# A change to a kernel

A Trainium2 kernel in raw Bass. Each change is traced through the code before it is run; then its result is given, and at the end why.

## The inputs

From the reference program:

~~~python
D_MODEL = 1024
BATCH = 1
SEQ = 512
DEPTH = 1
D_A = 512
HEAD_DIM_A = 128
N_HEADS_A = D_A // HEAD_DIM_A
CHUNK_A = 64
N_HEADS_B = 8
HEAD_DIM_B = 64
D_B = N_HEADS_B * HEAD_DIM_B
IDX_HEADS = 8
IDX_DIM = 64
TOPK_MAX = 256
Q_BLOCK = 128
N_BUCKETS = 32
MAX_DISTANCE = 128
ALPHA = (2 * DEPTH) ** 0.25
BETA = (8 * DEPTH) ** -0.25
LN_EPS = 1e-5
RMS_EPS = 1e-6
SPLITS = [D_A, D_A, D_A, D_A, D_B, D_B, D_B, D_B, IDX_HEADS * IDX_DIM, IDX_DIM, IDX_HEADS, D_MODEL, D_MODEL]
N_IN = sum(SPLITS)
kernel_name = "hgrn2_dsa_gated_hybrid_deepnorm"
_drawn_inputs = setup_inputs
def setup_inputs(seed: int = 0) -> dict:
    key = jax.random.key(seed)
    ks = jax.random.split(key, 12)
    f32 = jnp.float32
    x = jax.random.normal(ks[0], (BATCH, SEQ, D_MODEL), f32)
    w_in = jax.random.normal(ks[1], (DEPTH, D_MODEL, N_IN), f32) * D_MODEL ** -0.5
    b_in = jax.random.normal(ks[2], (DEPTH, N_IN), f32) * 0.02
    w_up_a = jax.random.normal(ks[3], (DEPTH, D_A, D_MODEL), f32) * (D_A ** -0.5) * BETA
    w_up_b = jax.random.normal(ks[4], (DEPTH, D_B, D_MODEL), f32) * (D_B ** -0.5) * BETA
    w_out = jax.random.normal(ks[5], (DEPTH, D_MODEL, D_MODEL), f32) * (D_MODEL ** -0.5) * BETA
    lb_logits = jax.random.normal(ks[6], (DEPTH, D_A), f32) * 0.5
    norm_a_g = 1.0 + 0.02 * jax.random.normal(ks[7], (DEPTH, D_A), f32)
    rel_bias = jax.random.normal(ks[8], (N_BUCKETS, N_HEADS_B), f32) * 0.5
    ln_g = 1.0 + 0.02 * jax.random.normal(ks[9], (DEPTH, D_MODEL), f32)
    ln_b = 0.02 * jax.random.normal(ks[10], (DEPTH, D_MODEL), f32)
    return {"x": x, "w_in": w_in, "b_in": b_in, "w_up_a": w_up_a, "w_up_b": w_up_b, "w_out": w_out,
            "lb_logits": lb_logits, "norm_a_g": norm_a_g, "rel_bias": rel_bias, "ln_g": ln_g, "ln_b": ln_b}
def setup_inputs(seed=0):
    import zlib
    import numpy as np
    out = dict(_drawn_inputs(seed))
    spreads = {}
    factors = {'b_in': 8.0,
     'w_up_b': 2.876,
     'norm_a_g': 8.0,
     'rel_bias': 8.0,
     'ln_g': 2.845,
     'ln_b': 2.92}
    for name, (base, spread) in spreads.items():
        noise = np.random.default_rng([zlib.crc32(name.encode()), seed]).standard_normal(out[name].shape)
        drawn = base * np.exp(spread * noise) if base else spread * noise
        out[name] = __import__('jax').numpy.asarray(drawn.astype(out[name].dtype))
    for name, factor in factors.items():
        out[name] = (out[name] * factor).astype(out[name].dtype)
    return out
~~~

## The kernel

This version passes the check below. Parts that the changes do not touch are left out, as marked.

~~~python
from contextlib import ExitStack
import numpy as np
import concourse.bass as bass
from concourse import mybir
F32 = mybir.dt.float32
F32R = mybir.dt.float32r
I32 = mybir.dt.int32
ALU = mybir.AluOpType
ACT = mybir.ActivationFunctionType
P = 128
D_MODEL, SEQ, DEPTH = 1024, 512, 1
D_A = D_B = 512
HEADS_A, HEADS_B, HEADS_I = 4, 8, 8
TOPK = min(256, SEQ // 4)
BUCKETS, MAX_DISTANCE = 32, 128
ALPHA = (2 * DEPTH) ** 0.25
LN_EPS, RMS_EPS = 1e-5, 1e-6
KT = D_MODEL // P
TB = SEQ // P
UW = 256
QSCALE = 64 ** -0.5
WSCALE = HEADS_I ** -0.5
NEG = -1e30
TAKEN = -3e38
F_FLOOR = -40.0
SEG = 64
NSEG = SEQ // SEG
LEVELS = (64, 32, 16, 8, 4, 2, 1)
UNITS = ["kiwi", "qi0", "qi1", "zb0", "zb1", "za0", "za1", "qb0", "kb0", "vb0", "qb1", "kb1", "vb1",
         "ia0", "ia1", "fa0", "qa0", "fa1", "qa1", "ga0", "ga1", "ga2", "ga3",
         "gb0", "gb1", "up0", "gb2", "up1", "gb3", "up2", "up3"]
NMAIN = len(UNITS)
NOUT = 4
NU = NMAIN + NOUT
COLUMNS = {"qa": 0, "fa": 512, "ia": 1024, "za": 1536, "qb": 2048, "kb": 2560, "vb": 3072, "zb": 3584,
           "qi": 4096, "ki": 4608, "wi": 4672, "ga": 4680, "gb": 5704}
WKI = 64 + HEADS_I
NPROJ = [sum(not n.startswith("up") for n in UNITS[:u]) for u in range(NMAIN + 1)]
DOTS = [(b, h) for b in range(1, TB) for h in range(HEADS_I)]
ITEMS = [(b, 4 * g + h) for g in range(2) for b in range(TB) for h in range(4)]
GROUPS = [(g, b) for g in range(2) for b in range(TB)]
QK0 = len(DOTS)
TREE0 = QK0 + len(ITEMS)
N_CONSTS = 6
T5W = SEQ + P
TREE = [("diag", 0), ("diag", 1), ("lv", 0), ("128", 0), ("256", 0), ("256", 1),
        ("lv", 1), ("lv", 2), ("lv", 3), ("lv", 4), ("lv", 5), ("lv", 6)]
NTREE = len(TREE)
Q_DOTS = 4 * 3
Q_ITEM = [39 + i if i < 16 else 55 + 2 * (i - 16) // 3 for i in range(len(ITEMS))]
Q_GROUP = [Q_ITEM[4 * n + 3] + 3 for n in range(len(GROUPS))]
Q_TREE = (73, 83)
Q_MERGE = 4 * UNITS.index("gb0")
TURNS = sorted([(q + 1, 0, i) for i, q in enumerate(Q_ITEM)] + [(q, 1, n) for n, q in enumerate(Q_GROUP)])
TURNS = [t[1:] for t in TURNS]
ROUNDS = TOPK // 8
def topk_rounds():
    plan = {}
    for b, first, per in ((1, 17, 2), (2, 25, 2), (3, 33, 1.5)):
        for r in range(ROUNDS):
            plan.setdefault(first + int(r / per), []).append((b, r))
    return plan
def lvl_item(pair, lv):
    return TREE0 + NTREE * pair + TREE.index(("lv", lv))
def hybrid_kernel(nc, x_t, x_tok, w_units, w_kiwi, b_cols, b_ia, b_vb, lb_cols, g_cols, rel_bias,
                  ln_g, ln_b, one_hot, ident, causal, tree_masks, out):
    with ExitStack() as ctx:
        def sb(name, shape, dt=F32, stack=ctx):
            return stack.enter_context(nc.sbuf_tensor(name, shape, dt))
        def sem(name):
            return ctx.enter_context(nc.semaphore(name))
        x_hi, x_lo = (sb(n, [P, KT, SEQ], F32R) for n in ("x_hi", "x_lo"))
        w_raw = sb("w_raw", [P, 2, KT * UW])
        w_hi, w_lo = (sb(n, [P, 2, KT, UW], F32R) for n in ("w_hi", "w_lo"))
# ... lines 75 to 78 left out
        bias = sb("bias", [P, 2 * NMAIN])
        bias_q = sb("bias_q", [P, 2 * NMAIN])
        bias_ia, bias_vb = sb("bias_ia", [P, D_A]), sb("bias_vb", [P, D_B])
        w_idx = sb("w_idx", [P, TB, HEADS_I])
        lb = sb("lb", [P, 7, HEADS_A])
        g_a = sb("g_a", [P, HEADS_A])
        eps = sb("eps", [P, 2])
        best8 = sb("best8", [P, 8])
        nmax = sb("nmax", [P, 2])
        prob_sum, prob_rcp = sb("prob_sum", [P, 2, 4]), sb("prob_rcp", [P, 2, 4])
        stats, aggr, rstd = sb("stats", [P, TB, 2, 6]), sb("aggr", [P, TB, 2]), sb("rstd", [P, TB, 2])
        z_a = sb("z_a", [P, HEADS_A, SEQ])
        z_b = sb("z_b", [P, HEADS_B // 2, SEQ])
        U1 = 78 * 1024 + 512
        with ExitStack() as s:
            q_idx = sb("q_idx", [P, 4, SEQ], stack=s)
            k_idx = sb("k_idx", [P, SEQ], stack=s)
            score = {b: sb(f"score{b}", [P, (b + 1) * P], stack=s) for b in range(1, TB)}
            relus = sb("relus", [P, 2, SEQ], stack=s)
            q_b, k_b = sb("q_b", [P, 4, SEQ], stack=s), sb("k_b", [P, 4, SEQ], stack=s)
            v_b = sb("v_b", [P, TB, D_B], stack=s)
            t5 = sb("t5", [P, HEADS_B, SEQ], stack=s)
            pen = {b: sb(f"pen{b}", [P, (b + 1) * P], stack=s) for b in range(1, TB)}
            logit = sb("logit", [P, 2, SEQ], stack=s)
            prob = sb("prob", [P, 2, SEQ], stack=s)
            prob_t = sb("prob_t", [P, 2, SEQ], stack=s)
            o_tok = sb("o_tok", [P, 2, 4 * 64], stack=s)
        with ExitStack() as s:
            cum = sb("cum", [P, HEADS_A, SEQ], stack=s)
# ... lines 108 to 136 left out
            ln_gb = sb("ln_gb", [P, 2, D_MODEL], stack=s)
            x_res = sb("x_res", [P, TB, D_MODEL], stack=s)
        ps = [ctx.enter_context(nc.psum_tensor(f"bank{i}", [P, 512], F32)) for i in range(8)]
        proj_bank, log_bank, turn_bank, out_bank = ps[0:2], ps[2:4], ps[4:6], ps[6:8]
        up_bank = log_bank + turn_bank
        y_bank = [out_bank + proj_bank, log_bank + turn_bank]
        t5_rep = nc.dram_tensor("t5_rep", [P, HEADS_B, T5W], F32).ap()
        x_in = [sem(f"x_in{k}") for k in range(KT)]
        w_in = [[sem(f"w_in{j}_{a}") for a in range(2)] for j in range(2)]
        early_in, k_twice = sem("early_in"), sem("k_twice")
        consts_in, table_in, rep_out, t5_in = sem("consts_in"), sem("table_in"), sem("rep_out"), sem("t5_in")
        ln_in = sem("ln_in")
        res_in = [sem(f"res_in{t}") for t in range(TB)]
        y_out = sem("y_out")
        table_full, table_done = sem("table_full"), sem("table_done")
        pool_set, bias_q_done = sem("pool_set"), sem("bias_q_done")
        lb_step, lb_exp, lb_log, dve_step = (sem(n) for n in ("lb_step", "lb_exp", "lb_log", "dve_step"))
        x_hi_done, x_lo_done = sem("x_hi_done"), sem("x_lo_done")
        hi_done, lo_done = sem("hi_done"), sem("lo_done")
        part_done = sem("part_done")
        proj_out = [sem(f"proj_out{j}") for j in range(2)]
        log_full, log_out = sem("log_full"), [sem(f"log_out{j}") for j in range(2)]
# ... lines 159 to 162 left out
        w_idx_done, relu_used, pen_done, topk_step = sem("w_idx_done"), sem("relu_used"), sem("pen_done"), sem("topk_step")
# ... lines 164 to 176 left out
        def unit_width(u):
            return WKI if u < NMAIN and UNITS[u] == "kiwi" else UW
        def raw(u):
            w = unit_width(u)
            return w_raw[:, u % 2, 0:KT * w].rearrange("p (k n) -> p k n", k=KT)
        def split_target(u, over_x, ring):
            if NMAIN <= u < NMAIN + 2:
                c = (u - NMAIN) * UW
                return over_x[:, :, c:c + UW]
            return ring[:, u % 2, :, 0:unit_width(u)]
        def wait_split_target(eng, u):
            gb3, up2, up3 = (UNITS.index(n) for n in ("gb3", "up2", "up3"))
            last = {NMAIN: gb3, NMAIN + 1: gb3, NMAIN + 2: up2, NMAIN + 3: up3}.get(u, u - 2)
            if last >= 0:
                eng.wait_ge(part_done, 2 * last + (2 if last else 1))
        def wait_proj_out(eng, name, i):
            eng.wait_ge(proj_out[i], NPROJ[UNITS.index(name)] + 1)
        def wait_log_out(eng, idx):
            eng.wait_ge(log_out[idx % 2], idx // 2 + 1)
        def wait_turn_out(eng, idx):
            eng.wait_ge(turn_out[idx % 2], idx // 2 + 1)
        def item_turn(i):
            return TURNS.index((0, i))
        def group_turn(n):
            return TURNS.index((1, n))
        def wait_tree_out(eng, p):
            wait_log_out(eng, TREE0 + NTREE * (p + 1) - 2)
            wait_log_out(eng, TREE0 + NTREE * (p + 1) - 1)
        def wait_lvl_multiplied(eng, p, lv):
            eng.wait_ge(log_full, TREE0 + NTREE * p + TREE.index(("lv", lv)) + 1)
        def items_at(q):
            return [i for i in range(len(ITEMS)) if Q_ITEM[i] == q]
        def groups_at(q):
            return [n for n in range(len(GROUPS)) if Q_GROUP[n] == q]
        def rows(h):
            return slice(64 * (h % 2), 64 * (h % 2) + 64)
        def queries(b):
            return slice(b * P, b * P + P)
        def tree_at(q):
            return [(p, n) for p in range(2) for n in range(NTREE) if Q_TREE[p] + n // 2 == q]
        def flat(ap):
            return ap.rearrange("p a t -> p (a t)")
        def groups(tile, h):
            return tile.rearrange("p (n w) -> p n w", w=2 * h)
        def strided(base, dims):
            return bass.AP(base.tensor, base.offset, [list(base.ap[0])] + dims)
        def att_blocks(a, h=None):
            step = SEQ + P
            if h is None:
                return strided(att[:, a, 0, 0:P], [[step, TB], [1, P]])
            return strided(att[:, a, 0, h:P], [[step, TB], [2 * h, 64 // h], [1, h]])
        def z_part(n):
            return (z_b if n < 4 else z_a)[:, n % 4, :]
        def wait_dist(eng, p, lv):
            if lv % 2:
                eng.wait_ge(dist_dve, 3 * p + lv // 2 + 1)
            else:
                eng.wait_ge(dist_pool, 4 * p + lv // 2 + 1)
        def part_out_at(q):
            u, i = (q // 4 - 1, 1) if q % 4 == 0 else (q // 4, 0)
            if u < 0 or q % 2 or not UNITS[u][2:].isdigit():
                return None
            return UNITS[u][:2], 2 * int(UNITS[u][2]) + i
        def merged_at(q):
            part = part_out_at(q)
            return part[1] if part and part[0] == "up" else None
        def level_distance(engine, p, lv):
            h = LEVELS[lv]
            c = groups(flat(cum[:, 2 * p:2 * p + 2, :]), h)
            return engine.tensor_tensor(groups(dec[:, lv % 2, :], h), c,
                                        c[:, :, h - 1:h].broadcast_to([P, 2 * SEQ // (2 * h), 2 * h]), ALU.subtract)
# ... lines 248 to 281 left out
        def _(pe):
            def split_product(dst, a_hi, a_lo, b_hi, b_lo, first, last):
                nc.tensor.matmul(dst, a_hi, b_hi, start=first, stop=False)
                nc.tensor.matmul(dst, a_hi, b_lo, start=False, stop=False)
                return nc.tensor.matmul(dst, a_lo, b_hi, start=False, stop=last)
            def wait_piece(u, k):
                if k % 2 == 0:
                    pe.wait_ge(lo_done, 4 * u + k // 2 + 1)
                if u == 0:
                    pe.wait_ge(x_lo_done, k + 1)
            def wait_bank(u, i):
                if NPROJ[u]:
                    pe.wait_ge(proj_out[i], NPROJ[u])
            def quarter_f(u, i, j):
                if j == 0:
                    wait_bank(u, i)
                c = slice(i * P, min(i * P + P, unit_width(u)))
                for k in range(4 * j, 4 * j + 4):
                    if i == 0:
                        wait_piece(u, k)
                    mm = split_product(proj_bank[i][0:c.stop - c.start, :], w_hi[:, u % 2, k, c], w_lo[:, u % 2, k, c],
                                       x_hi[:, k, :], x_lo[:, k, :], k == 0, k == KT - 1)
                if j == 1:
                    mm.then_inc(part_done, 1)
            def quarter_t(u, i, j):
                if j == 0:
                    wait_bank(u, i)
                tk = queries(2 * i + j)
                for k in range(KT):
                    if i == 0 and j == 0:
                        wait_piece(u, k)
                    mm = split_product(proj_bank[i][:, j * UW:(j + 1) * UW], x_hi[:, k, tk], x_lo[:, k, tk],
                                       w_hi[:, u % 2, k, :], w_lo[:, u % 2, k, :], k == 0, k == KT - 1)
                if j == 1:
                    mm.then_inc(part_done, 1)
            def turn_wi():
                wait_proj_out(pe, "kiwi", 0)
                pe.wait_ge(early_in, 32)
                for t in range(TB):
                    mm = nc.tensor.transpose(proj_bank[1][:, t * HEADS_I:(t + 1) * HEADS_I], k_idx[64:WKI, queries(t)],
                                             id_sb[64:WKI, 64:WKI])
                mm.then_inc(part_done, 1)
            def quarter_up(u, i, j):
                fill = 2 * (2 * int(UNITS[u][2]) + i) + j
                if fill < 2:
                    wait_log_out(pe, TREE0 + 2 * NTREE - 2 + fill)
                    pe.wait_ge(o_hi_done, 2 * (j + 1))
                    pe.wait_ge(o_lo_done, 2 * (j + 1))
                elif fill < 4:
                    wait_turn_out(pe, len(TURNS) + HEADS_A - 4 + fill)
                else:
                    pe.wait_ge(up_out[fill % 4], fill // 4)
                c = slice(i * P, i * P + P)
                for k in range(4 * j, 4 * j + 4):
                    if i == 0:
                        wait_piece(u, k)
                    mm = split_product(up_bank[fill % 4][:], w_hi[:, u % 2, k, c], w_lo[:, u % 2, k, c],
                                       o_hi[:, k, :], o_lo[:, k, :], k % 4 == 0, k % 4 == 3)
                if j == 1:
                    mm.then_inc(part_done, 1)
            def log_slot(idx):
                if idx >= 2:
                    wait_log_out(pe, idx - 2)
                return log_bank[idx % 2]
            def dots(i):
                b, h = DOTS[i]
                dst = log_slot(i)
                if i == 0:
                    for name in ("qi0", "qi1"):
                        wait_proj_out(pe, name, 0)
                        wait_proj_out(pe, name, 1)
                    pe.wait_ge(k_twice, 1)
                n = (b + 1) * P
                nc.tensor.matmul(dst[:, 0:n], q_idx[rows(h), h // 2, queries(b)], k_idx[rows(h), 0:n],
                                 start=True, stop=True).then_inc(log_full, 1)
            def scores(i):
                b, h = ITEMS[i]
                dst = log_slot(QK0 + i)
                if b == 0 and h % 2 == 0:
                    wait_proj_out(pe, f"qb{h // 4}", h // 2 % 2)
                    wait_proj_out(pe, f"kb{h // 4}", h // 2 % 2)
                n = (b + 1) * P
                nc.tensor.matmul(dst[:, 0:n], q_b[rows(h), h // 2, queries(b)], k_b[rows(h), h // 2, 0:n],
                                 start=True, stop=True).then_inc(log_full, 1)
            def turn_probs(i):
                b, h = ITEMS[i]
                n = item_turn(i)
                pe.wait_ge(exp_done, i + 1)
                if n >= 2:
                    wait_turn_out(pe, n - 2)
                for c in range(b + 1):
                    mm = nc.tensor.transpose(turn_bank[n % 2][:, queries(c)], prob[:, i % 2, queries(c)], id_sb[:])
                mm.then_inc(turn_full, 1)
            def attend(i):
                b, h = ITEMS[i]
                n = i // 4
                wait_turn_out(pe, item_turn(i))
                if b == 0 and h % 4 == 0:
                    wait_proj_out(pe, f"vb{h // 4}", 0)
                    wait_proj_out(pe, f"vb{h // 4}", 1)
                if h % 4 == 0 and n >= 2:
                    pe.wait_ge(out_out[n % 2], n // 2)
                for c in range(b + 1):
                    mm = nc.tensor.matmul(out_bank[n % 2][:, h % 4 * 64:h % 4 * 64 + 64], prob_t[:, i % 2, queries(c)],
                                          v_b[:, c, h * 64:h * 64 + 64], start=(c == 0), stop=(c == b),
                                          skip_group_check=True)
                mm.then_inc(pv_done, 1)
            def turn_group(n):
                m = group_turn(n)
                pe.wait_ge(out_out[n % 2], n // 2 + 1)
                wait_turn_out(pe, m - 2)
                for c in range(2):
                    mm = nc.tensor.transpose(turn_bank[m % 2][:, queries(c)], o_tok[:, n % 2, queries(c)], id_sb[:])
                mm.then_inc(turn_full, 1)
            def tree(p, n):
                kind, m = TREE[n]
# ... lines 398 to 425 left out
                else:
                    pe.wait_ge(far_done, 6 * p + 6)
                    for t in range(2):
                        mm = nc.tensor.matmul(dst[:, t * 256:t * 256 + 256], far[:, 2, m, queries(t)],
                                              far[:, 3, m, :], start=True, stop=True)
                mm.then_inc(log_full, 1)
            def recur(h):
                bank = out_bank[h % 2]
                pe.wait_ge(out_out[h % 2], len(GROUPS) // 2 + h // 2)
                wait_tree_out(pe, h // 2)
                if h == 0:
                    wait_proj_out(pe, "ia1", 0)
                    wait_proj_out(pe, "ia1", 1)
                for s in range(TB):
                    mm = nc.tensor.matmul(bank[:, s * P:SEQ], v_a[:, s, queries(h)], att[:, h % 2, s, s * P:SEQ],
                                          start=(s == 0), stop=(s == TB - 1), skip_group_check=True)
                mm.then_inc(recur_done, 1)
            def mean_square(h):
                i = len(TURNS) + h
                pe.wait_ge(sq_done, h + 1)
                wait_turn_out(pe, i - 2)
                nc.tensor.matmul(turn_bank[i % 2][:], ones_sb[:], square[:, h % 2, :], start=True,
                                 stop=True).then_inc(turn_full, 1)
            def side(q):
                if q == 4:
# ... lines 451 to 462 left out
                for p, n in tree_at(q):
                    tree(p, n)
                for h in range(HEADS_A):
                    if q == Q_TREE[h // 2] + 7:
                        recur(h)
                    if q == Q_TREE[h // 2] + 8:
                        mean_square(h)
            def t5_table():
                pe.wait_ge(table_in, 32)
                for c in range(2):
                    mm = nc.tensor.matmul(turn_bank[c][0:HEADS_B, 0:T5W // 2], rel_sb[:],
                                          hot_sb[:, c * T5W // 2:(c + 1) * T5W // 2], start=True, stop=True)
                mm.then_inc(table_full, 1)
            for u, name in enumerate(UNITS):
                for q in range(4):
                    i, j = q // 2, q % 2
                    if name.startswith("up"):
                        quarter_up(u, i, j)
                    elif name[:2] in ("vb", "ia"):
# ... lines 482 to 488 left out
            for half in range(2):
                pe.wait_ge(lo_done, 4 * (NMAIN + 2 * half + 2))
                for t in range(TB):
                    bank = y_bank[half][t]
                    if half == 0 and t < 2:
                        pe.wait_ge(out_out[t], len(GROUPS) // 2 + 2)
                    elif half == 0:
                        pe.wait_ge(proj_out[t - 2], NPROJ[NMAIN])
                    else:
                        pe.wait_ge(up_out[t], 2 * KT // 4)
                    for k in range(KT):
# ... lines 500 to 504 left out
                        else:
                            mm = split_product(bank[:].rearrange("p (s n) -> p s n", s=2), *m,
                                               w_hi[:, :, k, :], w_lo[:, :, k, :], k == 0, k == KT - 1)
                    mm.then_inc(y_full, 1)
        @block.scalar
        def _(act):
            def round_tiles(u, k):
                nc.scalar.activation(split_target(u, x_hi, w_hi)[:, k, :], raw(u)[:, k, :],
                                     ACT.Copy).then_inc(hi_done, 1)
            def split_hi(u, a):
                if u == 0:
                    act.wait_ge(w_in[0][0], 16)
                else:
                    act.wait_ge(w_in[u % 2][a], 16 * (u // 2 + (a == 0 or u % 2)))
                if a == 0:
                    wait_split_target(act, u)
                round_tiles(u, slice(4 * a, 4 * a + 4))
            def leave_bank(u, i):
                name = UNITS[u]
                kind = name[:2]
                if kind in ("vb", "ia", "up") or (name == "kiwi" and i == 1):
                    return
                act.wait_ge(part_done, 2 * u + i + 1)
                tile = 0 if name == "kiwi" else 2 * int(name[2]) + i
                c = 2 * u + i
                func, b_col, scale = ACT.Identity, bias[:, c:c + 1], 1.0
                if kind == "ki":
                    nc.scalar.activation(k_idx[0:WKI, :], proj_bank[0][0:WKI, :], ACT.Identity,
                                         bias=bias[0:WKI, c:c + 1]).then_inc(proj_out[0], 1)
                    nc.scalar.preload_act_table_set("sigmoid_and_others")
                    return
                elif kind == "qi":
                    dst = q_idx[:, tile, :]
                elif kind == "qb":
                    dst, b_col, scale = q_b[:, tile, :], bias_q[:, c:c + 1], QSCALE
                    act.wait_ge(bias_q_done, 1)
                elif kind == "kb":
                    dst = k_b[:, tile, :]
                elif kind in ("zb", "za"):
                    n = 2 * (u - UNITS.index("zb0")) + i
                    if n == 0:
                        act.wait_ge(x_lo_done, KT)
                    nc.scalar.activation(gate_a[:, n, :], proj_bank[i][:], ACT.Sigmoid, bias=b_col).then_inc(z_sig, 1)
                    return
                elif kind in ("fa", "qa"):
                    dst = (cum if kind == "fa" else q_a)[:, tile, :]
                    if name == "fa0" and i == 0:
                        act.wait_ge(pen_done, TB - 1)
                elif kind == "ga":
                    dst = gate_a[:, tile, :]
                    if tile == 0:
                        wait_proj_out(act, "za1", 0)
                        wait_proj_out(act, "za1", 1)
                else:
                    dst, func = g_b[:, tile % 4, :], ACT.Sigmoid
                    if tile == 0:
                        act.wait_ge(branch_a, HEADS_A)
                    elif tile >= 4:
                        act.wait_ge(mix_done, tile - 3)
                nc.scalar.activation(dst, proj_bank[i][:], func, bias=b_col, scale=scale).then_inc(proj_out[i], 1)
            def relu(i):
                b, h = DOTS[i]
                act.wait_ge(log_full, i + 1)
                if i >= 2:
                    act.wait_ge(relu_used, i - 1)
                n = (b + 1) * P
                nc.scalar.activation(relus[:, i % 2, 0:n], log_bank[i % 2][:, 0:n], ACT.Relu,
                                     scale=QSCALE).then_inc(log_out[i % 2], 1)
            def softmax_exp(i):
                b, h = ITEMS[i]
                wait_log_out(act, QK0 + i)
                if i >= 2:
                    act.wait_ge(turn_full, item_turn(i - 2) + 1)
                if i >= 8:
                    act.wait_ge(rcp_done, i // 4 - 1)
                n = (b + 1) * P
                nc.scalar.activation(prob[:, i % 2, 0:n], logit[:, i % 2, 0:n], ACT.Exp,
                                     bias=nmax[:, i % 2:i % 2 + 1], scale=-1.0,
                                     accum_out=prob_sum[:, i // 4 % 2, h % 4:h % 4 + 1]).then_inc(exp_done, 1)
            def forget(p, n):
# ... lines 585 to 587 left out
                if n == 0:
                    if p == 0:
                        act.wait_ge(lb_step, 4)
                        nc.scalar.activation(lb[:, 6, :], lb[:, 5, :], ACT.Ln, bias=1.0, scale=-1.0).then_inc(lb_log, 1)
                    nc.scalar.activation(dec[:, 0, :], dec[:, 0, :], ACT.Exp).then_inc(f_act, 1)
                elif n == 1:
                    nc.scalar.activation(dec[:, 0, :], dec[:, 0, :], ACT.Ln, bias=1.0).then_inc(f_act, 1)
                elif n == 2:
                    nc.scalar.activation(dec[:, 1, :], dec[:, 1, :], ACT.Exp, scale=-1.0).then_inc(f_act, 1)
# ... lines 597 to 609 left out
            def near_factors(p):
                act.wait_ge(cum_done, 2 * (p + 1))
                cp = cum[:, 2 * p:2 * p + 2, :]
                if p:
                    act.wait_ge(far_f_done, p)
                    wait_lvl_multiplied(act, 0, 0)
                    act.wait_ge(far_done, 6)
                nc.scalar.activation(far_g[:], cp[:, :, SEG - 1::SEG], ACT.Exp).then_inc(seg_decay, 1)
                nc.scalar.activation(q_r[:], cp, ACT.Exp).then_inc(rl_done, 1)
                wait_dist(act, p, 0)
                nc.scalar.activation(flat(k_l[:]), dec[:, 0, :], ACT.Exp).then_inc(rl_done, 1)
            def level_factors(p, lv):
                wait_dist(act, p, lv)
                h = LEVELS[lv]
                v = groups(dec[:, lv % 2, :], h)
                nc.scalar.activation(v[:, :, h:2 * h], v[:, :, h:2 * h], ACT.Exp).then_inc(fac_done, 1)
                nc.scalar.activation(v[:, :, 0:h], v[:, :, 0:h], ACT.Exp, scale=-1.0).then_inc(fac_done, 1)
# ... lines 627 to 644 left out
            def squares(h):
                act.wait_ge(recur_done, h + 1)
                if h >= 2:
                    act.wait_ge(branch_a, h - 1)
                nc.scalar.activation(square[:, h % 2, :], out_bank[h % 2][:], ACT.Square).then_inc(sq_done, 1)
            def inverse_rms(h):
                i = len(TURNS) + h
                act.wait_ge(turn_full, i + 1)
                nc.scalar.activation(square[:, h % 2, :], turn_bank[i % 2][:], ACT.Ln,
                                     bias=eps[:, 0:1]).then_inc(turn_out[i % 2], 1)
                wait_turn_out(act, i)
                nc.scalar.activation(square[:, h % 2, :], square[:, h % 2, :], ACT.Exp,
                                     scale=-0.5).then_inc(rms_done, 1)
            def round_merged(m):
                act.wait_ge(mix_done, m + 1)
                nc.scalar.activation(m_hi[:, m, :], mix[:, m % 2, :], ACT.Copy).then_inc(m_hi_done, 1)
# ... lines 661 to 736 left out
            for t in range(TB):
                act.wait_ge(y_aggr, t + 1)
                nc.scalar.activation(rstd[:, t, 0:1], aggr[:, t, 1:2], ACT.Ln, bias=eps[:, 1:2]).then_inc(ln_log, 1)
                act.wait_ge(ln_log, t + 1)
                nc.scalar.activation(rstd[:, t, 1:2], rstd[:, t, 0:1], ACT.Exp, scale=-0.5).then_inc(ln_rstd, 1)
        @block.vector
        def _(dve):
            steps = [0]
            def link(ins):
                steps[0] += 1
                ins.then_inc(dve_step, 1)
                dve.wait_ge(dve_step, steps[0])
            def split_x(k):
                dve.wait_ge(x_in[k], 16)
                nc.vector.tensor_copy(x_hi[:, k, :], x_raw[:, k, :]).then_inc(x_hi_done, 1)
                dve.wait_ge(x_hi_done, k + 1)
                nc.vector.tensor_tensor(x_lo[:, k, :], x_raw[:, k, :], x_hi[:, k, :].bitcast(F32),
                                        ALU.subtract).then_inc(x_lo_done, 1)
            def lower_bound():
                nc.vector.tensor_tensor(lb[:, 1, :], lb[:, 0, :], lb[:, 0, :], ALU.subtract).then_inc(lb_step, 1)
                dve.wait_ge(lb_exp, 1)
                nc.vector.reciprocal(lb[:, 3, :], lb[:, 2, :]).then_inc(lb_step, 1)
                dve.wait_ge(lb_step, 2)
                nc.vector.tensor_tensor(lb[:, 4, :], lb[:, 2, :], lb[:, 3, :], ALU.mult).then_inc(lb_step, 1)
                dve.wait_ge(lb_step, 3)
                nc.vector.tensor_tensor(lb[:, 5, :], lb[:, 4, :], lb[:, 4, :], ALU.subtract).then_inc(lb_step, 1)
                dve.wait_ge(lb_step, 4)
            def leave_bank(u, i):
                name = UNITS[u]
                kind = name[:2]
                if kind in ("vb", "ia"):
                    n = int(name[2])
                    c = slice(n * UW, n * UW + UW)
                    if kind == "ia":
                        dve.wait_ge(rep_out, 16)
                    dve.wait_ge(part_done, 2 * u + i + 1)
                    row = (bias_vb if kind == "vb" else bias_ia)[:, c].unsqueeze(1).broadcast_to([P, 2, UW])
                    nc.vector.tensor_tensor((v_b if kind == "vb" else v_a)[:, 2 * i:2 * i + 2, c],
                                            proj_bank[i][:].rearrange("p (t n) -> p t n", t=2), row,
                                            ALU.add).then_inc(proj_out[i], 1)
                elif kind in ("zb", "za"):
                    n = 2 * (u - UNITS.index("zb0")) + i
                    dve.wait_ge(z_sig, n + 1)
                    nc.vector.scalar_tensor_tensor(out=z_part(n), in0=proj_bank[i][:],
                                                   scalar=bias[:, 2 * u + i:2 * u + i + 1], in1=gate_a[:, n, :],
                                                   op0=ALU.add, op1=ALU.mult).then_inc(proj_out[i], 1)
                elif name == "kiwi" and i == 1:
                    dve.wait_ge(part_done, 2 * u + 2)
                    nc.vector.tensor_scalar(
                        w_idx[:], proj_bank[1][:, 0:TB * HEADS_I].rearrange("p (t h) -> p t h", t=TB),
                        WSCALE, None, ALU.mult).then_inc(proj_out[1], 1)
                    nc.vector.tensor_copy(k_idx[64:P, :], k_idx[0:64, :]).then_inc(k_twice, 1)
            def add_score(i):
                b, h = DOTS[i]
                wait_log_out(dve, i)
                n = (b + 1) * P
                w = w_idx[:, b, h:h + 1]
                if i == 0:
                    wait_proj_out(dve, "kiwi", 1)
                    dve.wait_ge(consts_in, 16 * N_CONSTS)
                if h == 0:
                    ins = nc.vector.tensor_scalar(score[b][:], relus[:, i % 2, 0:n], w, None, ALU.mult)
                else:
                    dve.wait_ge(relu_used, i)
                    ins = nc.vector.scalar_tensor_tensor(out=score[b][:], in0=relus[:, i % 2, 0:n], scalar=w,
                                                         in1=score[b][:], op0=ALU.mult, op1=ALU.add)
                ins.then_inc(relu_used, 1)
                if h == HEADS_I - 1:
                    dve.wait_ge(relu_used, i + 1)
                    diag = score[b][:, b * P:b * P + P]
                    link(nc.vector.tensor_tensor(diag, diag, causal_sb[:], ALU.add))
            def topk_round(b, r):
                link(nc.vector.max(best8[:], score[b][:]))
                link(nc.vector.match_replace(score[b][:], best8[:], score[b][:], TAKEN))
                if r == ROUNDS - 1:
                    nc.vector.tensor_scalar(pen[b][:], score[b][:], TAKEN, NEG, ALU.not_equal,
                                            ALU.mult).then_inc(pen_done, 1)
            def move_probs(i):
                b, h = ITEMS[i]
                m = item_turn(i)
                dve.wait_ge(turn_full, m + 1)
                if i >= 2:
                    dve.wait_ge(pv_done, i - 1)
                n = (b + 1) * P
                nc.vector.tensor_copy(prob_t[:, i % 2, 0:n], turn_bank[m % 2][:, 0:n]).then_inc(turn_out[m % 2], 1)
            def logits(i):
                b, h = ITEMS[i]
                dve.wait_ge(log_full, QK0 + i + 1)
                dve.wait_ge(logit_pre, i + 1)
                if i >= 2:
                    dve.wait_ge(exp_done, i - 1)
                n = (b + 1) * P
                lg = logit[:, i % 2, 0:n]
                nc.vector.tensor_tensor_reduce(out=lg, in0=log_bank[i % 2][:, 0:n], in1=lg, scale=-1.0, scalar=3e38,
                                               op0=ALU.add, op1=ALU.min,
                                               accum_out=nmax[:, i % 2:i % 2 + 1]).then_inc(log_out[i % 2], 1)
            def divide_group(n):
                dve.wait_ge(exp_done, 4 * n + 4)
                if n >= 2:
                    dve.wait_ge(out_out[n % 2], n // 2)
                    dve.wait_ge(turn_full, group_turn(n - 2) + 1)
                nc.vector.reciprocal(prob_rcp[:, n % 2, :], prob_sum[:, n % 2, :]).then_inc(rcp_done, 1)
                dve.wait_ge(rcp_done, n + 1)
                dve.wait_ge(pv_done, 4 * n + 4)
                nc.vector.tensor_tensor(o_tok[:, n % 2, :].rearrange("p (h d) -> p h d", h=4),
                                        out_bank[n % 2][:, 0:256].rearrange("p (h d) -> p h d", h=4),
                                        prob_rcp[:, n % 2, :].unsqueeze(2).broadcast_to([P, 4, 64]),
                                        ALU.mult).then_inc(out_out[n % 2], 1)
            def gate_group(n):
                g, b = GROUPS[n]
                m = group_turn(n)
                dve.wait_ge(turn_full, m + 1)
                if n == 0:
                    for name in ("zb0", "zb1"):
                        wait_proj_out(dve, name, 0)
                        wait_proj_out(dve, name, 1)
                z = z_b[:, 2 * g:2 * g + 2, queries(b)]
                nc.vector.tensor_tensor(z, turn_bank[m % 2][:, 0:256].rearrange("p (c t) -> p c t", c=2), z,
                                        ALU.mult).then_inc(turn_out[m % 2], 1)
            def forget(p, n):
                f = flat(cum[:, 2 * p:2 * p + 2, :])
# ... lines 858 to 884 left out
            def near_products(p):
                dve.wait_ge(rl_done, 2 * p + 2)
                dve.wait_ge(k_done, 2 * (p + 1))
                nc.vector.tensor_tensor(q_r[:], q_r[:], q_a[:, 2 * p:2 * p + 2, :], ALU.mult).then_inc(near_done, 1)
                nc.vector.tensor_tensor(k_l[:], k_l[:], k_a[:], ALU.mult).then_inc(near_done, 1)
# ... lines 890 to 906 left out
            def distance(p, lv):
                if lv > 1:
                    dve.wait_ge(qk_done, 2 * (6 * p + lv - 2))
                level_distance(nc.vector, p, lv).then_inc(dist_dve, 1)
# ... lines 911 to 948 left out
            def link_level(p, lv):
                wait_log_out(dve, TREE0 + NTREE * p + TREE.index(("lv", lv - 1)))
            def gate_branch_a(h):
                dve.wait_ge(rms_done, h + 1)
                for name in ("za0", "za1"):
                    wait_proj_out(dve, name, 0)
                    wait_proj_out(dve, name, 1)
                root = square[:, h % 2, :]
                nc.vector.tensor_tensor(root, out_bank[h % 2][:], root, ALU.mult).then_inc(out_out[h % 2], 1)
                dve.wait_ge(out_out[h % 2], len(GROUPS) // 2 + h // 2 + 1)
                nc.vector.scalar_tensor_tensor(out=z_a[:, h, :], in0=root, scalar=g_a[:, h:h + 1], in1=z_a[:, h, :],
                                               op0=ALU.mult, op1=ALU.mult).then_inc(branch_a, 1)
            def split_branches(j):
                z = z_a if j < 2 else z_b
                dve.wait_ge(branch_a, HEADS_A)
                dve.wait_ge(o_hi_done, j + 1)
                nc.vector.tensor_tensor(flat(o_lo[:, 2 * j:2 * j + 2, :]), flat(z[:, 2 * j % 4:2 * j % 4 + 2, :]),
                                        flat(o_hi[:, 2 * j:2 * j + 2, :]).bitcast(F32),
                                        ALU.subtract).then_inc(o_lo_done, 1)
# ... lines 968 to 985 left out
            def residual(t, half):
                c = slice(half * 512, half * 512 + 512)
                dve.wait_ge(y_full, TB * half + t + 1)
                dve.wait_ge(res_in[t], 16)
                link(nc.vector.scalar_tensor_tensor(out=y_sb[:, t, c], in0=x_res[:, t, c], scalar=ALPHA,
                                                    in1=y_bank[half][t][:], op0=ALU.mult, op1=ALU.add))
                link(nc.vector.bn_stats(stats[:, t, half, :], y_sb[:, t, c]))
# ... lines 993 to 1077 left out
            def split_lo(u, j):
                pool.wait_ge(hi_done, 2 * u + j // 2 + 1)
                k = slice(2 * j, 2 * j + 2)
                nc.gpsimd.tensor_tensor(split_target(u, x_lo, w_lo)[:, k, :], raw(u)[:, k, :],
                                        split_target(u, x_hi, w_hi)[:, k, :].bitcast(F32),
                                        ALU.subtract).then_inc(lo_done, 1)
            def bias_and_penalty(i):
                b, h = ITEMS[i]
                if i == 0:
                    pool.wait_ge(t5_in, 16)
                    pool.wait_ge(consts_in, 16 * N_CONSTS)
                if h == 0 and b:
                    pool.wait_ge(pen_done, b)
                if i >= 2:
                    pool.wait_ge(exp_done, i - 1)
                n = (b + 1) * P
                nc.gpsimd.tensor_tensor(logit[:, i % 2, 0:n], t5[:, h, SEQ - n:SEQ], pen[b][:] if b else causal_sb[:],
                                        ALU.add).then_inc(logit_pre, 1)
            def make_reset():
                pool.wait_ge(pv_done, len(ITEMS))
                nc.gpsimd.memset(far_f[:], 1.0)
                nc.gpsimd.memset(reset[:], 1.0).then_inc(reset_set, 1)
                pool.wait_ge(reset_set, 1)
                nc.gpsimd.memset(reset[:, 0:SEQ:SEG], 0.0).then_inc(reset_set, 1)
            def end_distance(p):
                pool.wait_ge(cum_done, 2 * (p + 1))
                c = flat(cum[:, 2 * p:2 * p + 2, :]).rearrange("p (s t) -> p s t", t=SEG)
                nc.gpsimd.tensor_tensor(dec[:, 0, :].rearrange("p (s t) -> p s t", t=SEG),
                                        c[:, :, SEG - 1:SEG].broadcast_to([P, 2 * NSEG, SEG]), c,
                                        ALU.subtract).then_inc(dist_pool, 1)
# ... lines 1108 to 1126 left out
            def distance(p, lv):
                if lv == 2:
                    pool.wait_ge(rl_done, 2 * p + 2)
                else:
                    pool.wait_ge(qk_done, 2 * (6 * p + lv - 2))
                level_distance(nc.gpsimd, p, lv).then_inc(dist_pool, 1)
# ... lines 1133 to 1165 left out
def t5_one_hot():
    d = np.arange(SEQ - 1, -1, -1)
    exact = BUCKETS // 2
    large = exact + (np.log(np.maximum(d, 1).astype(np.float32) / np.float32(exact))
                     / np.float32(np.log(MAX_DISTANCE / exact)) * (BUCKETS - exact)).astype(np.int32)
    bucket = np.where(d < exact, d, np.minimum(large, BUCKETS - 1))
    hot = np.zeros((BUCKETS, T5W), np.float32)
    hot[bucket, np.arange(SEQ)] = 1.0
    return hot
def tree_level_masks():
    key, n = np.arange(P)[:, None], np.arange(64)[None, :]
    return np.stack([(key // (2 * h) == n // h) & (key % (2 * h) < h) for h in LEVELS], 1).astype(np.int32)
def kernel(**inputs):
# ... lines 1179 to 1182 left out
    def unit(rows_by_tile):
        return rows_by_tile.reshape(KT, P, -1).transpose(1, 0, 2).reshape(P, -1)
    units, b_cols = [], np.zeros((P, 2 * NMAIN), np.float32)
    for u, name in enumerate(UNITS):
        kind = name[:2]
# ... lines 1188 to 1212 left out
    args = [nc.dram_tensor(f"in_{k}", v.shape, mybir.dt.from_np(v.dtype), kind="ExternalInput").ap()
            for k, v in arrays.items()]
    out = nc.dram_tensor("out_0", (TB, P, D_MODEL), F32, kind="ExternalOutput").ap()
# ... lines 1216 to 1219 left out
~~~

## The check

Each version is built for the chip and then run in the instruction-level simulator with its race detector on. The run must end, and the outputs must be finite and agree with the reference within bounds. A version can fail by a data race, a semaphore race, a deadlock, NaN or inf, wrong values, a read of memory that it has not written, or a refusal by the build. The simulator fills memory that was never written with NaN and refuses most reads of bytes that still belong to an earlier tile.

## Change 1, to the kernel above

~~~diff
--- before.py
+++ after.py
@@ -35,7 +35,7 @@
 COLUMNS = {"qa": 0, "fa": 512, "ia": 1024, "za": 1536, "qb": 2048, "kb": 2560, "vb": 3072, "zb": 3584,
            "qi": 4096, "ki": 4608, "wi": 4672, "ga": 4680, "gb": 5704}
 WKI = 64 + HEADS_I
-NPROJ = [sum(not n.startswith("up") for n in UNITS[:u]) for u in range(NMAIN + 1)]
+NPROJ = [sum(n != "kiwi" and not n.startswith("up") for n in UNITS[:u]) for u in range(NMAIN + 1)]
 DOTS = [(b, h) for b in range(1, TB) for h in range(HEADS_I)]
 ITEMS = [(b, 4 * g + h) for g in range(2) for b in range(TB) for h in range(4)]
 GROUPS = [(g, b) for g in range(2) for b in range(TB)]
@@ -46,6 +46,7 @@
 TREE = [("diag", 0), ("diag", 1), ("lv", 0), ("128", 0), ("256", 0), ("256", 1),
         ("lv", 1), ("lv", 2), ("lv", 3), ("lv", 4), ("lv", 5), ("lv", 6)]
 NTREE = len(TREE)
+TREE_AT = [0, 0, 1, 1, 2, 2, 3, 3, 4, 4, 5, 5]
 Q_DOTS = 4 * 3
 Q_ITEM = [39 + i if i < 16 else 55 + 2 * (i - 16) // 3 for i in range(len(ITEMS))]
 Q_GROUP = [Q_ITEM[4 * n + 3] + 3 for n in range(len(GROUPS))]
@@ -91,11 +92,13 @@
         z_b = sb("z_b", [P, HEADS_B // 2, SEQ])
         U1 = 78 * 1024 + 512
         with ExitStack() as s:
-            q_idx = sb("q_idx", [P, 4, SEQ], stack=s)
-            k_idx = sb("k_idx", [P, SEQ], stack=s)
+            k_hi2, k_lo2 = sb("k_hi2", [P, SEQ], F32R, s), sb("k_lo2", [P, SEQ], F32R, s)
+            with ExitStack() as s2:
+                q_hl = sb("q_hl", [P, HEADS_I, SEQ], F32R, s2)
+            q_b, k_b = sb("q_b", [P, 4, SEQ], stack=s), sb("k_b", [P, 4, SEQ], stack=s)
             score = {b: sb(f"score{b}", [P, (b + 1) * P], stack=s) for b in range(1, TB)}
+            wi_t = score[TB - 1][64:WKI, :]
             relus = sb("relus", [P, 2, SEQ], stack=s)
-            q_b, k_b = sb("q_b", [P, 4, SEQ], stack=s), sb("k_b", [P, 4, SEQ], stack=s)
             v_b = sb("v_b", [P, TB, D_B], stack=s)
             t5 = sb("t5", [P, HEADS_B, SEQ], stack=s)
             pen = {b: sb(f"pen{b}", [P, (b + 1) * P], stack=s) for b in range(1, TB)}
@@ -143,7 +146,9 @@
         t5_rep = nc.dram_tensor("t5_rep", [P, HEADS_B, T5W], F32).ap()
         x_in = [sem(f"x_in{k}") for k in range(KT)]
         w_in = [[sem(f"w_in{j}_{a}") for a in range(2)] for j in range(2)]
-        early_in, k_twice = sem("early_in"), sem("k_twice")
+        early_in = sem("early_in")
+        k_hi_done, q_hi_done, wi_done, kiwi_out, k_twice = (
+            sem(n) for n in ("k_hi_done", "q_hi_done", "wi_done", "kiwi_out", "k_twice"))
         consts_in, table_in, rep_out, t5_in = sem("consts_in"), sem("table_in"), sem("rep_out"), sem("t5_in")
         ln_in = sem("ln_in")
         res_in = [sem(f"res_in{t}") for t in range(TB)]
@@ -213,7 +218,7 @@
         def queries(b):
             return slice(b * P, b * P + P)
         def tree_at(q):
-            return [(p, n) for p in range(2) for n in range(NTREE) if Q_TREE[p] + n // 2 == q]
+            return [(p, n) for p in range(2) for n in range(NTREE) if Q_TREE[p] + TREE_AT[n] == q]
         def flat(ap):
             return ap.rearrange("p a t -> p (a t)")
         def groups(tile, h):
@@ -290,16 +295,19 @@
                 if u == 0:
                     pe.wait_ge(x_lo_done, k + 1)
             def wait_bank(u, i):
+                if u == 1 and i == 1:
+                    pe.wait_ge(kiwi_out, 1)
                 if NPROJ[u]:
                     pe.wait_ge(proj_out[i], NPROJ[u])
             def quarter_f(u, i, j):
+                bank = proj_bank[1 if UNITS[u] == "kiwi" else i]
                 if j == 0:
                     wait_bank(u, i)
                 c = slice(i * P, min(i * P + P, unit_width(u)))
                 for k in range(4 * j, 4 * j + 4):
                     if i == 0:
                         wait_piece(u, k)
-                    mm = split_product(proj_bank[i][0:c.stop - c.start, :], w_hi[:, u % 2, k, c], w_lo[:, u % 2, k, c],
+                    mm = split_product(bank[0:c.stop - c.start, :], w_hi[:, u % 2, k, c], w_lo[:, u % 2, k, c],
                                        x_hi[:, k, :], x_lo[:, k, :], k == 0, k == KT - 1)
                 if j == 1:
                     mm.then_inc(part_done, 1)
@@ -315,10 +323,10 @@
                 if j == 1:
                     mm.then_inc(part_done, 1)
             def turn_wi():
-                wait_proj_out(pe, "kiwi", 0)
+                pe.wait_ge(wi_done, 1)
                 pe.wait_ge(early_in, 32)
                 for t in range(TB):
-                    mm = nc.tensor.transpose(proj_bank[1][:, t * HEADS_I:(t + 1) * HEADS_I], k_idx[64:WKI, queries(t)],
+                    mm = nc.tensor.transpose(turn_bank[0][:, t * HEADS_I:(t + 1) * HEADS_I], wi_t[:, queries(t)],
                                              id_sb[64:WKI, 64:WKI])
                 mm.then_inc(part_done, 1)
             def quarter_up(u, i, j):
@@ -350,10 +358,11 @@
                     for name in ("qi0", "qi1"):
                         wait_proj_out(pe, name, 0)
                         wait_proj_out(pe, name, 1)
-                    pe.wait_ge(k_twice, 1)
+                    pe.wait_ge(k_twice, 2)
                 n = (b + 1) * P
-                nc.tensor.matmul(dst[:, 0:n], q_idx[rows(h), h // 2, queries(b)], k_idx[rows(h), 0:n],
-                                 start=True, stop=True).then_inc(log_full, 1)
+                nc.tensor.matmul(dst[:, 0:n], q_hl[:, h, queries(b)], k_hi2[:, 0:n], start=True, stop=False)
+                nc.tensor.matmul(dst[:, 0:n], q_hl[rows(h), h, queries(b)], k_lo2[rows(h), 0:n],
+                                 start=False, stop=True).then_inc(log_full, 1)
             def scores(i):
                 b, h = ITEMS[i]
                 dst = log_slot(QK0 + i)
@@ -469,6 +478,7 @@
                         mean_square(h)
             def t5_table():
                 pe.wait_ge(table_in, 32)
+                pe.wait_ge(w_idx_done, 1)
                 for c in range(2):
                     mm = nc.tensor.matmul(turn_bank[c][0:HEADS_B, 0:T5W // 2], rel_sb[:],
                                           hot_sb[:, c * T5W // 2:(c + 1) * T5W // 2], start=True, stop=True)
@@ -529,12 +539,17 @@
                 c = 2 * u + i
                 func, b_col, scale = ACT.Identity, bias[:, c:c + 1], 1.0
                 if kind == "ki":
-                    nc.scalar.activation(k_idx[0:WKI, :], proj_bank[0][0:WKI, :], ACT.Identity,
-                                         bias=bias[0:WKI, c:c + 1]).then_inc(proj_out[0], 1)
+                    nc.scalar.activation(k_hi2[0:64, :], proj_bank[1][0:64, :], ACT.Identity,
+                                         bias=bias[0:64, c:c + 1]).then_inc(k_hi_done, 1)
+                    nc.scalar.activation(wi_t, proj_bank[1][64:WKI, :], ACT.Identity,
+                                         bias=bias[64:WKI, c:c + 1]).then_inc(wi_done, 1)
                     nc.scalar.preload_act_table_set("sigmoid_and_others")
                     return
                 elif kind == "qi":
-                    dst = q_idx[:, tile, :]
+                    for h in (2 * tile, 2 * tile + 1):
+                        nc.scalar.activation(q_hl[rows(h), h, :], proj_bank[i][rows(h), :], ACT.Identity,
+                                             bias=bias[rows(h), c:c + 1]).then_inc(q_hi_done, 1)
+                    return
                 elif kind == "qb":
                     dst, b_col, scale = q_b[:, tile, :], bias_q[:, c:c + 1], QSCALE
                     act.wait_ge(bias_q_done, 1)
@@ -764,7 +779,21 @@
             def leave_bank(u, i):
                 name = UNITS[u]
                 kind = name[:2]
-                if kind in ("vb", "ia"):
+                if name == "kiwi" and i == 0:
+                    dve.wait_ge(k_hi_done, 1)
+                    dve.wait_ge(wi_done, 1)
+                    nc.vector.scalar_tensor_tensor(out=k_lo2[0:64, :], in0=proj_bank[1][0:64, :],
+                                                   scalar=bias[0:64, 2 * u:2 * u + 1], in1=k_hi2[0:64, :].bitcast(F32),
+                                                   op0=ALU.add, op1=ALU.subtract).then_inc(kiwi_out, 1)
+                elif kind == "qi":
+                    c = 2 * u + i
+                    for h in (4 * int(name[2]) + 2 * i, 4 * int(name[2]) + 2 * i + 1):
+                        dve.wait_ge(q_hi_done, h + 1)
+                        ins = nc.vector.scalar_tensor_tensor(
+                            out=q_hl[rows(h + 1), h, :], in0=proj_bank[i][rows(h), :], scalar=bias[rows(h), c:c + 1],
+                            in1=q_hl[rows(h), h, :].bitcast(F32), op0=ALU.add, op1=ALU.subtract)
+                    ins.then_inc(proj_out[i], 1)
+                elif kind in ("vb", "ia"):
                     n = int(name[2])
                     c = slice(n * UW, n * UW + UW)
                     if kind == "ia":
@@ -783,16 +812,18 @@
                 elif name == "kiwi" and i == 1:
                     dve.wait_ge(part_done, 2 * u + 2)
                     nc.vector.tensor_scalar(
-                        w_idx[:], proj_bank[1][:, 0:TB * HEADS_I].rearrange("p (t h) -> p t h", t=TB),
-                        WSCALE, None, ALU.mult).then_inc(proj_out[1], 1)
-                    nc.vector.tensor_copy(k_idx[64:P, :], k_idx[0:64, :]).then_inc(k_twice, 1)
+                        w_idx[:], turn_bank[0][:, 0:TB * HEADS_I].rearrange("p (t h) -> p t h", t=TB),
+                        WSCALE, None, ALU.mult).then_inc(w_idx_done, 1)
+                    dve.wait_ge(kiwi_out, 1)
+                    nc.vector.tensor_copy(k_lo2[64:P, :], k_lo2[0:64, :]).then_inc(k_twice, 1)
+                    nc.vector.tensor_copy(k_hi2[64:P, :], k_hi2[0:64, :]).then_inc(k_twice, 1)
             def add_score(i):
                 b, h = DOTS[i]
                 wait_log_out(dve, i)
                 n = (b + 1) * P
                 w = w_idx[:, b, h:h + 1]
                 if i == 0:
-                    wait_proj_out(dve, "kiwi", 1)
+                    dve.wait_ge(w_idx_done, 1)
                     dve.wait_ge(consts_in, 16 * N_CONSTS)
                 if h == 0:
                     ins = nc.vector.tensor_scalar(score[b][:], relus[:, i % 2, 0:n], w, None, ALU.mult)
~~~

### Trace

1. Hunks in order.
- `NPROJ` drops "kiwi", so every `proj_out` threshold falls by one.
- `TREE_AT` is a list, used by `tree_at`.
- `q_idx`, `k_idx` become `k_hi2`, `k_lo2` (F32R) and `q_hl` in a nested stack. `q_b`, `k_b` move up, and `wi_t` is a view of `score[3]` rows 64 to 71.
- New semaphores: `k_hi_done`, `q_hi_done`, `wi_done`, `kiwi_out`. `k_twice` now counts to 2, and `w_idx_done` comes into use.
- PE: kiwi goes into `proj_bank[1]`, `turn_wi` into `turn_bank[0]`, `dots` becomes two matmuls, and `t5_table` gains a wait.
- ACT: kiwi and qi write high parts.
- DVE: kiwi and qi write low parts, and the w_idx source and copies change.

2. Counts. `NPROJ[0]`=0, `NPROJ[1]`=0, `NPROJ[2]`=1, `NPROJ[3]`=2. Kiwi no longer increments `proj_out` on either bank. For qi0 the wait is `proj_out[i]` >= 1, met by DVE's `ins.then_inc(proj_out[i], 1)`; for qi1 it is 2. zb0 then makes 3. At the end `proj_out[t - 2]` waits `NPROJ[NMAIN]`, again without kiwi. The thresholds match the increments. `TREE_AT` holds n // 2 for n = 0 to 11, so the tree schedule is unchanged.

3. Bank 1 at the start. Kiwi fills rows 0 to 71 of `proj_bank[1]`, and `part_done` becomes 1. ACT reads rows 0:64 (`k_hi_done`) and then 64:72 (`wi_done`). DVE waits for both, reads rows 0:64 and raises `kiwi_out`. Can qi0 overwrite the bank too soon? qi0 i=0 uses bank 0, untouched so far. i=1 meets `if u == 1 and i == 1: pe.wait_ge(kiwi_out, 1)`, and DVE's two waits carry both ACT reads into that increment.

4. `wi_t`. ACT writes `score[3][64:72, 0:512]` before `wi_done`; `turn_wi` waits for it, and the identity slice is also on partitions 64:72. The first `add_score` with b=3 overwrites those bytes on DVE after DVE's own wait on `part_done` 2, which follows the transposes. Eight partitions starting at 64 on both sides of the ACT instruction raise no legality issue.

5. `turn_bank[0]`. `turn_wi` writes columns 0:32, DVE reads them and raises `w_idx_done`, and `t5_table` waits for that before writing the bank. If `t5_table` stood ahead of `turn_wi` in PE's queue, PE would wait for ever. The call sites lie in left-out lines (`side` and the unit loop). The printed count requires `turn_wi` to increment before qi0's first half raises `part_done` to 3 at quarter 5; where `t5_table` stands is not printed, nor is DVE's call loop. This remains a residual risk, not a finding.

6. The qi split. For qi0 i=0, ACT writes `q_hl[0:64, 0]` and then `q_hl[64:128, 1]`, raising `q_hi_done` to 1 and 2. DVE for h=0 waits 1 and writes `q_hl[64:128, 0]`; for h=1 it waits 2 and writes `q_hl[0:64, 1]`. The last trip, qi1 i=1, has h=6,7 on both engines and waits 7, 8. Do ACT and DVE collide in one PSUM bank? While ACT reads rows 64:128 for h=1, DVE may read rows 0:64 for h=0. The Trainium skill's PSUM page sets a collision per bank and 32-partition quadrant, and measured different quadrants of one bank as clean. The SBUF writes at that moment go to different head columns.

7. DVE operands and order. `in0` is PSUM; `in1` and the scalar are SBUF on the same rows as `in0`, so there is one PSUM tensor and no cross-quadrant SBUF pair. The output shifts by 64 partitions, an aligned start. Only the second instruction of a pair increments, but the Trainium skill's PSUM page calls the VectorE queue strict FIFO, and its VectorE page says that the next operation does not start until the pipe empties, so the increment follows the first write too. DVE's reads of `bias` come after ACT's reads of the same columns through `k_hi_done` and `q_hi_done`.

8. `k_twice`. The low copy waits `kiwi_out` (a same-engine read after write), and the high copy reads rows ordered by `k_hi_done`. `dots` waits 2, so both halves are present.

9. The dot product. The first matmul contracts all 128 rows: q_hi·k_hi + q_lo·k_hi, because `k_hi2` repeats its halves. The second adds q_hi·k_lo on `rows(h)` with `start=False`, over the same columns 0:n (256, 384, 512). That is the sum `split_product` forms, with F32R on both sides. Could the two collide as row tiles in one bank? The first occupies every row group, so the second cannot run beside it; the next dot uses the other log bank.

10. Overlay inside the first stack. `q_hl` takes 8·512·4 = 16 KiB, and `q_b` plus `k_b` take the same 16 KiB. qb0 is unit 7, so ACT first writes `q_b` at `part_done` 15, quarter 29. Are the 24 dots issued before that? The issue rate is in `side`, left out. `Q_DOTS` is 12, and `topk_rounds` starts b=1, 2, 3 at 17, 25, 33, so a rate of two per quarter would end at 23. PE matmuls complete in program order, so `part_done` 15 would then cover the reads. The printed lines suggest order without fully proving it.

11. Overlay with the second stack. The first stack shrinks from 77 to 71 KiB. `cum` covers 0 to 8 KiB: now `k_hi2`, `k_lo2` and `q_b` tiles 0, 1. fa0 (quarters 60 to 63) writes tiles 0, 1 over the k buffers, long unused. fa1 (from 68) writes tiles 2, 3 over `q_b` tiles 0, 1, whose readers are items 0 to 15 at quarters 39 to 54; `part_done` orders them. Tensors after `cum` are left out, so their overlap with the moved `k_b`, `v_b` and `t5` cannot be checked.

12. Weighing. No printed line leads to a fault: counts, banks, partitions, and the high and low terms agree. The riskiest new access is ACT's write of `q_b` over `q_hl`, closed by `act.wait_ge(part_done, 2 * u + i + 1)` if the dots precede quarter 29. After it come the shifted overlay, where a data race would be the likely failure, and the place of `t5_table`, where a deadlock would. The forecast is a pass.

Verdict before the run: it passes the check (chance of passing: 72 in 100).

### Result

The version passed the check.

## Why change 1 passed

A near version failed with a data race:

~~~text
PsumBankConflict: PSUM bank conflict (core 0): PE WRITE(bank0) and the earlier Activation READ(bank0) both use PSUM bank 0, partitions 64-95, and nothing orders them: the earlier instruction is Activation instruction #17 and engine PE is only synchronized with Activation instructions through #16.
Prior Instruction I-2974 : ACT Activation out=[dt.float32@score3_set+32768:[[512, 8], [1, 512]]] in=[dt.float32@bank0_set+32768:[[512, 8], [1, 512]], dt.float32@bias_set+3968:[[62, 8], [1, 1]], 1, 0] func=ActivationFunctionType.Identity  update:S[wi_done]++1
[cut]
~~~

From that version to this one (the hunks that bear on the fault; 5 others are left out):

~~~diff
--- before.py
+++ after.py
@@ -36,5 +36,5 @@
            "qi": 4096, "ki": 4608, "wi": 4672, "ga": 4680, "gb": 5704}
 WKI = 64 + HEADS_I
-NPROJ = [sum(not n.startswith("up") for n in UNITS[:u]) for u in range(NMAIN + 1)]
+NPROJ = [sum(n != "kiwi" and not n.startswith("up") for n in UNITS[:u]) for u in range(NMAIN + 1)]
 DOTS = [(b, h) for b in range(1, TB) for h in range(HEADS_I)]
 ITEMS = [(b, 4 * g + h) for g in range(2) for b in range(TB) for h in range(4)]
@@ -148,5 +148,6 @@
         w_in = [[sem(f"w_in{j}_{a}") for a in range(2)] for j in range(2)]
         early_in = sem("early_in")
-        k_hi_done, q_hi_done, wi_done, k_twice = (sem(n) for n in ("k_hi_done", "q_hi_done", "wi_done", "k_twice"))
+        k_hi_done, q_hi_done, wi_done, kiwi_out, k_twice = (
+            sem(n) for n in ("k_hi_done", "q_hi_done", "wi_done", "kiwi_out", "k_twice"))
         consts_in, table_in, rep_out, t5_in = sem("consts_in"), sem("table_in"), sem("rep_out"), sem("t5_in")
         ln_in = sem("ln_in")
@@ -295,7 +296,10 @@
                     pe.wait_ge(x_lo_done, k + 1)
             def wait_bank(u, i):
+                if u == 1 and i == 1:
+                    pe.wait_ge(kiwi_out, 1)
                 if NPROJ[u]:
                     pe.wait_ge(proj_out[i], NPROJ[u])
             def quarter_f(u, i, j):
+                bank = proj_bank[1 if UNITS[u] == "kiwi" else i]
                 if j == 0:
                     wait_bank(u, i)
@@ -304,5 +308,5 @@
                     if i == 0:
                         wait_piece(u, k)
-                    mm = split_product(proj_bank[i][0:c.stop - c.start, :], w_hi[:, u % 2, k, c], w_lo[:, u % 2, k, c],
+                    mm = split_product(bank[0:c.stop - c.start, :], w_hi[:, u % 2, k, c], w_lo[:, u % 2, k, c],
                                        x_hi[:, k, :], x_lo[:, k, :], k == 0, k == KT - 1)
                 if j == 1:
@@ -535,7 +540,7 @@
                 func, b_col, scale = ACT.Identity, bias[:, c:c + 1], 1.0
                 if kind == "ki":
-                    nc.scalar.activation(k_hi2[0:64, :], proj_bank[0][0:64, :], ACT.Identity,
+                    nc.scalar.activation(k_hi2[0:64, :], proj_bank[1][0:64, :], ACT.Identity,
                                          bias=bias[0:64, c:c + 1]).then_inc(k_hi_done, 1)
-                    nc.scalar.activation(wi_t, proj_bank[0][64:WKI, :], ACT.Identity,
+                    nc.scalar.activation(wi_t, proj_bank[1][64:WKI, :], ACT.Identity,
                                          bias=bias[64:WKI, c:c + 1]).then_inc(wi_done, 1)
                     nc.scalar.preload_act_table_set("sigmoid_and_others")
@@ -777,7 +782,8 @@
                 if name == "kiwi" and i == 0:
                     dve.wait_ge(k_hi_done, 1)
-                    nc.vector.scalar_tensor_tensor(out=k_lo2[0:64, :], in0=proj_bank[0][0:64, :],
+                    dve.wait_ge(wi_done, 1)
+                    nc.vector.scalar_tensor_tensor(out=k_lo2[0:64, :], in0=proj_bank[1][0:64, :],
                                                    scalar=bias[0:64, 2 * u:2 * u + 1], in1=k_hi2[0:64, :].bitcast(F32),
-                                                   op0=ALU.add, op1=ALU.subtract).then_inc(proj_out[0], 1)
+                                                   op0=ALU.add, op1=ALU.subtract).then_inc(kiwi_out, 1)
                 elif kind == "qi":
                     c = 2 * u + i
~~~

The weakest place is the reuse of the kiwi bank. ACT reads it twice, rows 0:64 raising `k_hi_done` and then rows 64:72 raising `wi_done`, while DVE reads only rows 0:64. In this version kiwi fills `proj_bank[1]`, so qi0's first half writes the unused bank 0. Its second half meets `pe.wait_ge(kiwi_out, 1)`. DVE raises `kiwi_out` only after `dve.wait_ge(wi_done, 1)`, so one increment covers both ACT reads and DVE's own.

The near version kept kiwi in bank 0. DVE waited for `k_hi_done` alone and raised `proj_out[0]`, and qi0's first half, with `NPROJ[1]` equal to 1, waited only for that. The message names ACT's read of 8 partitions of bank 0 with `update:S[wi_done]++1` as Activation #17, against a PE write on partitions 64-95, PE being synchronized through #16 (likely the `k_hi_done` read).

The deciding rule is in the message and on the PSUM page of the Trainium skill: two engines on one bank and quadrant need an order. That page reports a hardware collision error for such overlaps; this kernel on a chip is not run.

The trace in hindsight. Step 3 decided it: `kiwi_out` carries both ACT reads to PE, the order the near version lacked.

One premise is too broad. Step 7: "the next operation does not start until the pipe empties". The VectorE page says a next op that is not held starts earlier, and that DRAIN is not a visibility fence. By that page's model the second instruction here is held, since its PSUM input starts in another quadrant than the last (64 against 0), so the conclusion stands.

Steps 5, 10 and 11 rested on left-out lines: the place of `t5_table`, the issue rate of the dots, the tensors after `cum`. The pass settles these for the simulator. The other counts agree on recount, including 77 to 71 KiB and quarter 29.

To carry over. When one reader of a PSUM bank becomes several across engines, check that the increment releasing the bank follows every read, including a second read by the same engine on other partitions.
